# A change to a kernel

A Trainium2 kernel in raw Bass. Each change is traced through the code before it is run; then its result is given, and at the end why.

## The inputs

From the reference program:

~~~python
D_MODEL = 1024
BATCH = 1
SEQ = 1024
DEPTH = 2
D_MIX = D_MODEL
A_WIDTH = D_MIX // 2
A_GROUPS = 8
A_GDIM = A_WIDTH // A_GROUPS
CHUNK = 128
B_HEADS = 8
HEAD_DIM = (D_MIX - A_WIDTH) // B_HEADS
B_WIDTH = B_HEADS * HEAD_DIM
IDX_HEADS = 8
IDX_DIM = HEAD_DIM
TOPK_MAX = 256
Q_BLOCK = 128
ROPE_THETA = 10000.0
LN_EPS = 1e-5
ALPHA = (2.0 * DEPTH) ** 0.25
BETA = (8.0 * DEPTH) ** -0.25
SPLITS = (A_WIDTH, A_WIDTH, A_WIDTH, B_WIDTH, HEAD_DIM, HEAD_DIM, B_WIDTH,
          IDX_HEADS * IDX_DIM, IDX_DIM, IDX_HEADS)
D_IN = sum(SPLITS)
SPLIT_POINTS = tuple(int(p) for p in np.cumsum(SPLITS)[:-1])
DEPTH_2 = 1
GRID_W = 64
PLE_DIM = 256
ATT_HEADS = 8
ATT_KV_HEADS = 2
HEAD_DIM_2 = 128
DN_HEADS = 8
DN_DK = 128
DN_DV = 128
CONV_K = 5
CHUNK_2 = 64
EPS = 1e-6
ATT_W = ATT_HEADS * HEAD_DIM_2
KV_W = ATT_KV_HEADS * HEAD_DIM_2
DN_KW = DN_HEADS * DN_DK
DN_VW = DN_HEADS * DN_DV
_drawn_inputs = setup_inputs
def setup_inputs(seed=0):
    out = dict(first_inputs(seed))
    for name, value in second_inputs(seed + 1).items():
        if name != "x":
            out[name + "_2"] = value
    return out
def setup_inputs(seed=0):
    import zlib
    import numpy as np
    out = dict(_drawn_inputs(seed))
    spreads = {}
    factors = {'v_norm_g': 8.0,
     'v_norm_b': 8.0,
     'b_spatial': 8.0,
     'norm_pre_2': 2.885,
     'q_norm_2': 8.0,
     'k_norm_2': 8.0,
     'dn_norm_2': 21.26,
     'norm_post_2': 13.985,
     'ple_norm_2': 18.176}
    for name, (base, spread) in spreads.items():
        noise = np.random.default_rng([zlib.crc32(name.encode()), seed]).standard_normal(out[name].shape)
        drawn = base * np.exp(spread * noise) if base else spread * noise
        out[name] = __import__('jax').numpy.asarray(drawn.astype(out[name].dtype))
    for name, factor in factors.items():
        out[name] = (out[name] * factor).astype(out[name].dtype)
    return out
~~~

## The kernel

This version passes the check below. Parts that the changes do not touch are left out, as marked.

~~~python
from contextlib import ExitStack
import numpy as np
import concourse.bass as bass
from concourse import mybir
F32 = mybir.dt.float32
F32R = mybir.dt.float32r
I32 = mybir.dt.int32
U32 = mybir.dt.uint32
ALU = mybir.AluOpType
ACT = mybir.ActivationFunctionType
AX = mybir.AxisListType.X
P = 128
SEQ = 1024
D = 1024
NT = SEQ // P
KC = D // P
HALF = 512
# ... lines 18 to 21 left out
HEADS = 8
# ... lines 23 to 36 left out
D2 = 128
QH, KVH = 8, 2
# ... lines 39 to 43 left out
AQ0, AK0, AV0, AZ0, DQ0, DK0, DV0, DB0, DA0, DZ0, GA0, GN0, IN_W = O2
PLE = 256
HG = 4
# ... lines 47 to 76 left out
class Core:
    def __init__(self, nc, t, keep):
        self.nc, self.t, self.keep, self.n = nc, t, keep, 0
        self.sems = []
        self.out_stored = [nc.alloc_semaphore(f"out_stored{i}") for i in range(3)]
        self.ps = keep.enter_context(nc.psum_tensor("psum", [P, 8, HALF], F32))
    def sem(self, name):
        self.n += 1
        self.sems.append(self.nc.alloc_semaphore(f"{name}_{self.n}"))
        return self.sems[-1]
# ... lines 87 to 91 left out
    def sb(self, ctx, name, shape, dt=F32, side="left"):
        self.n += 1
        return ctx.enter_context(self.nc.sbuf_tensor(name, shape, dt, side=side))
class Layer:
    def __init__(self, k, ctx):
        l = k.layer
        self.qs = k.sb(ctx, f"qs_{l}", [P, HEADS, SEQ], F32R)
        self.ks = k.sb(ctx, f"ks_{l}", [P, 2, SEQ], F32R)
        self.val = k.sb(ctx, f"val_{l}", [P, NT, 2, HD])
        self.widx = k.sb(ctx, f"widx_{l}", [P, NT, HEADS])
        self.score = k.sb(ctx, f"score_{l}", [P, SC_OFF[-1]])
# ... lines 103 to 119 left out
class Conditioning:
    def __init__(self, k, jobs, wa, homes):
        self.k, self.jobs, self.bufs, self.acc, self.wa = k, jobs, len(wa), homes, wa
        self.pieces = KC * len(jobs)
        self.s_w = [k.sem(f"w_ada{i}") for i in range(len(wa))]
        self.s_zero, self.s_bias, self.s_acc, self.s_col, self.s_kept = (k.sem(n) for n in (
            "acc_zero", "bias_loaded", "accumulated", "mod_columns", "mod_kept"))
# ... lines 127 to 130 left out
    def load_bias(self, sp):
        sp.wait_ge(self.s_zero, 1)
        for acc, (l, part, width) in zip(self.acc, self.jobs):
            row = self.k.t["b_ada"][l:l + 1, part * D:part * D + width].rearrange("a (b q) -> a b q", q=P)
            sp.dma_start(acc[0:1], row).then_inc(self.s_bias, 16)
    def load(self, sp, r):
        j, kc = divmod(r, KC)
# ... lines 138 to 144 left out
        j, kc = divmod(r, KC)
# ... lines 146 to 163 left out
class FirstTile:
    def __init__(self, k, ctx, l):
        self.k, self.l = k, l
        self.w_qi = k.sb(ctx, f"w_qi_{l}", [P, KC, HALF], side="right")
        self.w_sm = k.sb(ctx, f"w_sm_{l}", [P, KC, SMALL], side="right")
        self.x = k.sb(ctx, f"x_first_{l}", [P, D], side="right")
        self.hf = k.sb(ctx, f"hf_first_{l}", [P, KC, P], side="right")
        self.st = k.sb(ctx, f"st_first_{l}", [P, 2, 6], side="right")
        self.mv = k.sb(ctx, f"mv_first_{l}", [P, 2], side="right")
        self.rs = k.sb(ctx, f"rstd_first_{l}", [P, 1], side="right")
        self.power = k.sb(ctx, f"power_first_{l}", [P, 1], side="right")
        (self.s_x, self.s_w, self.s_st, self.s_mv, self.s_pow, self.s_rstd, self.s_xn, self.s_xT, self.s_hf) = (
            k.sem(n) for n in ("first_loaded", "first_w_loaded", "first_stats", "first_mean_var", "first_pow", "first_rstd",
                               "first_xn", "first_xT", "first_hT"))
# ... lines 178 to 207 left out
        for kc in range(KC):
# ... lines 209 to 211 left out
class InputsAhead:
    def __init__(self, k, ctx):
        self.k = k
        self.w0 = k.sb(ctx, "fw0", [P, 2, KC, HALF], F32R, side="right")
        self.hs0 = k.sb(ctx, "fhs0", [P, 2, KC, P], F32R, side="right")
        self.x1 = k.sb(ctx, "fx1", [P, D], side="right")
        self.npre = k.sb(ctx, "npre", [P, KC], side="right")
        self.ss = k.sb(ctx, "fss_ahead", [P, 2], side="right")
        self.rs = k.sb(ctx, "frs_ahead", [P, 2], side="right")
        self.power = k.sb(ctx, "fpow_ahead", [P, 1], side="right")
        (self.s_np, self.s_sx, self.s_pow, self.s_rx, self.s_xn, self.s_xT, self.s_hf, self.s_hi, self.s_lo, self.s_st,
         self.s_whi, self.s_wlo) = (k.sem(n) for n in (
             "pre_norm_loaded", "ahead_squares", "ahead_pow", "ahead_rstd", "ahead_xn", "ahead_xT", "ahead_h_float",
             "ahead_h_hi", "ahead_h_lo", "ahead_h_stored", "ahead_w_hi", "ahead_w_lo"))
        self.s_x = [k.sem(f"ahead_x_loaded{i}") for i in range(2)]
        self.s_w = [k.sem(f"ahead_w_loaded{i}") for i in range(4)]
    def lend(self, stg):
        self.raw = [stg[i // 2][:, (i % 2) * HALF:(i % 2 + 1) * HALF] for i in range(4)]
# ... lines 230 to 269 left out
        for kc in range(KC):
# ... lines 271 to 275 left out
    def split(self, dve):
# ... lines 277 to 298 left out
        block = ctx.enter_context(nc.Block())
# ... lines 300 to 365 left out
def stage_index_inputs(k, l, x_in, h, first):
    nc, t, ps = k.nc, k.t, k.ps
    XB = 2
    with ExitStack() as ctx:
# ... lines 370 to 390 left out
        s_hf, s_hi, s_lo = k.sem("hT_float"), k.sem("hT_hi"), k.sem("hT_lo")
# ... lines 392 to 398 left out
        block = ctx.enter_context(nc.Block())
# ... lines 400 to 513 left out
        def _(dve):
# ... lines 515 to 553 left out
            def hi(n):
# ... lines 555 to 571 left out
def stage_select(k, l, h, block):
    nc, t, ps = k.nc, k.t, k.ps
    BLOCKS = range(FREE_BLOCKS, NT)
    NB = len(BLOCKS)
# ... lines 576 to 584 left out
    with ExitStack() as ctx:
        ring = h.qs[:, :, :].rearrange("p r (x n) -> p r x n", x=2)
        RING, STAGING, LEAD, TMP = HEADS, 3, 2, 4
# ... lines 588 to 591 left out
        tmp = [k.sb(ctx, f"ptmp{i}_{l}", [P, HALF]) for i in range(TMP)]
# ... lines 593 to 604 left out
        kept = k.sb(ctx, f"kept_{l}", [P, NB], U32)
# ... lines 606 to 608 left out
        s_w = [k.sem(f"w_loaded{i}") for i in range(STAGING)]
        s_st = [k.sem(f"stored{i}") for i in range(TMP)]
        s_hi, s_lo, s_used, s_mm, s_ev, s_pre = (k.sem(n) for n in (
# ... lines 612 to 754 left out
        def _(pool):
# ... lines 756 to 770 left out
            def step(bits, i, found):
                r = i if bits is HI_BITS else len(HI_BITS) + i
                last = i == len(bits) - 1
                following = bits[i + 1:i + 3] + [0.0, 0.0]
# ... lines 775 to 890 left out
        done.s_lo, done.slices = s_lo, PRE + SLICES
        done.s_ev, done.s_st, done.TMP = s_ev, s_st, TMP
    return done
def stage_attend(k, l, h, block, done, following):
# ... lines 895 to 902 left out
    with ExitStack() as ctx:
# ... lines 904 to 928 left out
        s_qk, s_msk, s_nm, s_exp, s_ri, s_T, s_pT, s_pv, s_km, s_zs, s_y, s_ch = (k.sem(n) for n in (
            "scores", "masked", "neg_max", "exps", "inverse_sums", "turned", "turned_kept", "values", "mix_kept",
            "z_times_values", "y_b", "dve_chain"))
        s_in, s_hi, s_lo, s_mv, s_rstd, s_vc, s_vg, s_vn, s_uz, s_wm, s_mix, s_pow = (k.sem(n) for n in (
# ... lines 933 to 1312 left out
        following.s_bst, following.s_ast, following.stores = s_bst, s_ast, NT // 2
        following.s_qk, following.scores, following.s_msk = s_qk, N, s_msk
        following.s_pv, following.values = s_pv, N // GH
        following.s_y, following.s_pT, following.turns = s_y, s_pT, turn_at[N]
class OutputAhead:
    LEAD, EARLY_W, STAGING = 3, 3, 4
    ORDER = (1, 2, 3, 0, 4, 5, 6, 7)
    STG_AT = 4 * (HEADS * SEQ + 2 * SEQ + NT * 2 * HD + NT * HEADS + SC_OFF[-1]) + 4 * (17408 + 512)
    def __init__(self, k, l, base):
        self.k, self.l, self.base = k, l, base
        self.stg = [k.nc.alloc_sbuf_tensor_at(f"ostg{i}_{l}", [P, D], F32, offset=base + self.STG_AT + 4 * D * i)
                    for i in range(self.EARLY_W)]
        self.SMALL_AT = self.STG_AT + 4 * D * self.EARLY_W
        self.yf = [k.nc.alloc_sbuf_tensor_at(f"oyf_early{i}_{l}", [P, KC, P], F32,
                                             offset=base + self.SMALL_AT + 256 + 4 * D * i) for i in range(self.LEAD)]
        self.s_wl = [k.sem(f"w_loaded{i}") for i in range(self.STAGING)]
        self.s_yl = [k.sem(f"early_y_loaded{i}") for i in range(self.LEAD)]
    def load_w(self, sp, slices):
        for kc in slices:
# ... lines 1332 to 1336 left out
def stage_first_output(k, l, x_in, x_out, first, ahead, block, begun):
    nc, t, ps = k.nc, k.t, k.ps
    with ExitStack() as ctx:
        w = k.sb(ctx, f"w_out_{l}", [P, 2, KC, D], F32R)
        STAGING, LEAD, SLOTS, ORDER = begun.STAGING, begun.LEAD, 4, begun.ORDER
# ... lines 1342 to 1557 left out
def stage_attention_inputs(k, a, ahead):
# ... lines 1559 to 1565 left out
    SLICES, STAGING = CH * KC, 4
    with ExitStack() as ctx:
# ... lines 1568 to 1570 left out
        hs = [ahead.hs0, k.sb(ctx, "fhs1", [P, 2, KC, P], F32R)]
# ... lines 1572 to 1592 left out
        s_w = [k.sem(f"w_loaded{i}") for i in range(STAGING)]
        s_st = [k.sem(f"h_stored{i}") for i in range(2)]
        block = ctx.enter_context(nc.Block())
        def unit(n, c):
            return UNITS.index((n, c))
        def last(n):
# ... lines 1599 to 1602 left out
        def _(sp):
            win = t["w_in_2"][0].rearrange("(k p) n -> p k n", p=P)
# ... lines 1605 to 1833 left out
def stage_dense_attention(k, a, branch):
# ... lines 1835 to 1839 left out
    with ExitStack() as ctx:
# ... lines 1841 to 1850 left out
        s_qk, s_nm, s_exp, s_ri, s_row, s_rk, s_T, s_pT, s_lo, s_pv, s_o, s_ch = (k.sem(n) for n in (
# ... lines 1852 to 1857 left out
        block = ctx.enter_context(nc.Block())
# ... lines 1859 to 1992 left out
        def _(dve):
# ... lines 1994 to 2015 left out
            for m in range(KVH):
                dve.wait_ge(s_khi, m + 1)
                dve.tensor_tensor(ks[:, 1, m, :], a.kT[:, m, :], ks[:, 0, m, :].bitcast(F32),
                                  ALU.subtract).then_inc(s_klo, 1)
# ... lines 2020 to 2032 left out
class BranchAhead:
    def __init__(self, k, mem_at):
        row = 4 * SEQ
        at = k.nc.alloc_sbuf_tensor_at
        self.h = [at("ahead_bh_hi", [P, SEQ], F32R, offset=mem_at), at("ahead_bh_lo", [P, SEQ], F32R, offset=mem_at + KC * row)]
# ... lines 2038 to 2043 stand in the diff
        self.ms = [k.sb(ctx, f"mms{i}", [P, 2, KC, P], F32R, side="right") for i in range(self.TILES)]
        self.w0 = k.sb(ctx, "mw0", [P, 2, D], F32R, side="right")
        self.s_mhi, self.s_mlo = k.sem("mix_hi_ahead"), k.sem("mix_lo_ahead")
def stage_branch(k, yT, w_branch, gate_off, silu_off, mix_out, y_in=None, mix_in=None, ahead=None, conv=None, first=None):
    nc, t, ps = k.nc, k.t, k.ps
    tag = "n" if mix_in is not None else "a"
    kinds = [(what, c) for what in ("silu", "gate", "branch") for c in range(2)]
    GATED = 4
    RING, STAGING, LEAD, TMP, U = 4, 3, 2, 3, 8
    SLICES = len(kinds) * KC
    DONE = 1 if first else 0
    with ExitStack() as ctx:
        hs = k.sb(ctx, f"bhs{tag}", [P, 2, KC, SEQ], F32R)
        mixT = k.sb(ctx, f"bmix{tag}", [P, KC, SEQ])
# ... lines 2058 to 2064 stand in the diff
        s_hi, s_lo, s_hhi, s_hlo, s_yhi, s_ylo = (k.sem(n) for n in ("w_hi", "w_lo", "hT_hi", "hT_lo", "y_hi", "y_lo"))
        s_used, s_mm, s_act, s_sm, s_in, s_mul, s_add, s_st = (k.sem(n) for n in (
            "slice_used", "projected", "activated", "silu_used", "mix_loaded", "multiplied", "mixed", "stored"))
        s_chi, s_clo = k.sem("conv_hi_ahead"), k.sem("conv_lo_ahead")
        block = ctx.enter_context(nc.Block())
        def loads(n, ring):
            return 16 * (n // ring + 1 - (1 if first and n % ring == 0 else 0))
# ... lines 2072 to 2075 left out
            else:
                eng.wait_ge(s_mm, U * (c + 1))
        @block.sync
# ... lines 2079 to 2084 stand in the diff
                if c == 0:
                    if kc >= 2 + DONE:
                        sp.wait_ge(s_hlo, kc - 1 - DONE)
                    sp.dma_start(hst[kc % 2][:, :], t["hTd"][:, kc, :]).then_inc(s_h[kc % 2], 16)
                if n >= STAGING + DONE:
                    sp.wait_ge(s_lo, n - STAGING + 1 - DONE)
                off = {"silu": silu_off, "gate": gate_off, "branch": 0}[what]
                off += part * HALF
                src = (wbr if what == "branch" else win)[:, kc, off:off + HALF]
                sp.dma_start(stg[n % STAGING][:, :], src).then_inc(s_w[n % STAGING], 16)
                if c == 0 and y_in is not None:
                    sp.dma_start(yT[:, kc, :], y_in[:, kc, :]).then_inc(s_y[kc // 4], 16)
                if conv and c == GATED + 1 and kc == 0:
                    for i in range(2):
                        sp.dma_start(hst[i][:, :].rearrange("p (c n) -> p c n", c=KC),
                                     win[:, :, DK0 + i * D2:DK0 + (i + 1) * D2]).then_inc(s_h[i], 16)
                if conv and c == GATED + 1 and kc == 3:
                    sp.wait_ge(s_clo, 1)
                    sp.dma_start(hst[0][:, :], t["hTd"][:, 0, :]).then_inc(s_h[0], 16)
                if mix_in is not None and c == GATED and kc == KC - 1:
                    sp.wait_ge(s_ylo, KC)
                    sp.dma_start(yT[:, :, :], mix_in).then_inc(s_in, 16)
# ... lines 2107 to 2113 stand in the diff
            for f in range(KC):
                sp.wait_ge(s_add, 2 * f + 2)
                sp.dma_start(mix_out[:, f, kept:], mixT[:, f, kept:]).then_inc(s_st, 16)
            sp.wait_ge(s_st, 16 * KC)
        @block.tensor
        def _(pe):
            for n in range(SLICES):
                c, kc = divmod(n, KC)
                if c == 0 and kc >= DONE:
                    pe.wait_ge(s_hlo, kc + 1 - DONE)
                if c == GATED:
                    pe.wait_ge(s_ylo, kc + 1)
                if n >= DONE:
                    pe.wait_ge(s_lo, n + 1 - DONE)
                w = ring[:, n % RING] if n >= DONE else first.w[:, :, :]
# ... lines 2129 to 2145 left out
        def _(act):
            def activate(c):
                what, part = kinds[c]
                for m in range(U):
# ... lines 2150 to 2152 left out
                    if what == "silu":
                        if u >= TMP:
                            act.wait_ge(s_sm, u - TMP + 1)
                        act.activation(tmp[u % TMP][:, :], ps[:, m, :], ACT.Silu).then_inc(s_act, 1)
# ... lines 2157 to 2159 left out
            for n in range(DONE, SLICES):
                act.wait_ge(s_w[n % STAGING], loads(n, STAGING))
                if n >= RING:
                    wait_slice(act, n - RING)
                act.activation(ring[:, n % RING, 0, :], stg[n % STAGING][:, :], ACT.Copy).then_inc(s_hi, 1)
                c, kc = divmod(n - LEAD, KC)
                if 0 <= c < GATED and kc == KC - 1:
                    activate(c)
# ... lines 2168 to 2174 stand in the diff
                    act.wait_ge(s_add, 8 if g == 0 else 15)
                    for n in range(ahead.TILES):
                        act.activation(ahead.ms[n][:, 0, 4 * g:4 * g + 4, :], mixT[:, 4 * g:4 * g + 4, n * P:(n + 1) * P],
                                       ACT.Copy).then_inc(ahead.s_mhi, 1)
        @block.gpsimd
        def _(pool):
            for n in range(DONE, SLICES):
                c, kc = divmod(n, KC)
                if c == 0:
                    pool.wait_ge(s_hhi, kc + 1 - DONE)
                    pool.tensor_tensor(hs[:, 1, kc, :], hst[kc % 2][:, :], hs[:, 0, kc, :].bitcast(F32),
                                       ALU.subtract).then_inc(s_hlo, 1)
                if c == GATED:
                    pool.wait_ge(s_yhi, kc + 1)
                    pool.tensor_tensor(hs[:, 1, kc, :], yT[:, kc, :], hs[:, 0, kc, :].bitcast(F32),
                                       ALU.subtract).then_inc(s_ylo, 1)
                pool.wait_ge(s_hi, n + 1 - DONE)
                pool.tensor_tensor(ring[:, n % RING, 1, :], stg[n % STAGING][:, :], ring[:, n % RING, 0, :].bitcast(F32),
                                   ALU.subtract).then_inc(s_lo, 1)
            if ahead:
# ... lines 2195 to 2208 stand in the diff
                f, half = divmod(u, 2)
                if y_in is not None and u % U == 0:
                    dve.wait_ge(s_y[u // U], 64)
                dve.wait_ge(s_act, u + 1)
                dst = yT[:, f, half * HALF:(half + 1) * HALF]
                dve.tensor_tensor(dst, dst, tmp[u % TMP][:, :], ALU.mult).then_inc(s_sm, 1)
            dve.wait_ge(s_sm, 2 * U)
            for kc in range(KC):
                wait_slice(dve, (GATED - 1) * KC + kc)
                dve.tensor_copy(hs[:, 0, kc, :], yT[:, kc, :]).then_inc(s_yhi, 1)
            def mix_low(g):
                for n in range(ahead.TILES):
                    dve.wait_ge(ahead.s_mhi, ahead.TILES * g + n + 1)
                    dve.tensor_tensor(ahead.ms[n][:, 1, 4 * g:4 * g + 4, :], mixT[:, 4 * g:4 * g + 4, n * P:(n + 1) * P],
                                      ahead.ms[n][:, 0, 4 * g:4 * g + 4, :].bitcast(F32),
                                      ALU.subtract).then_inc(ahead.s_mlo, 1)
# ... lines 2225 to 2250 left out
class ConvAhead:
    ROWS, LB = 4 * 3 * HG * D2, 4 * 2 * 16 * HG * 16
    def __init__(self, k, mem_at):
        self.h = k.nc.alloc_sbuf_tensor_at("ahead_h", [P, 2, SEQ], F32R, offset=mem_at + self.ROWS)
        self.w = k.nc.alloc_sbuf_tensor_at("ahead_w", [P, 2, 2, KC * D2], F32R, offset=mem_at + self.ROWS + self.LB)
class Scan:
    def __init__(self, k, ctx, hg):
        def pair(name, *shape):
            return [k.sb(ctx, f"{name}{r}_{hg}", [P, *shape], side="right") for r in range(2)]
        if hg == 0:
            self.jws = k.nc.alloc_sbuf_tensor_at("jws", [P, 2, KC, HG * P // (2 * KC)], F32R,
                                                 offset=k.nc.sbuf_top - 4 * HG * P)
        self.gap = pair("dgap", HG, P)
        self.md = pair("dmd", HG, P)
        self.NLT = pair("dnlt0_", HG, P)
        self.AT = pair("dat0_", HG, P)
        self.NLx = k.sb(ctx, f"dnlx_{hg}", [P, HG, P], side="right")
        self.Lb = k.sb(ctx, f"dlb0_{hg}", [P, 2, 16, HG, 16], side="right")
        self.rows = k.sb(ctx, f"drows_{hg}", [P, 3, HG * D2], side="right")
        self.Rb = [self.rows[:, r].rearrange("p (h q) -> p h q", h=HG) for r in range(2)]
        self.NLT1 = [self.rows[:, 2].rearrange("p (h q) -> p h q", h=HG),
                     k.sb(ctx, f"dnlt1_{hg}", [P, HG, P], side="right")[:, :, :]]
        self.Tc = k.sb(ctx, f"dtc_{hg}", [P, 2, HG, 16], side="right")
        self.part = k.sb(ctx, f"dpart_{hg}", [P, 2, HG, 15], side="right")
        self.subs = 0
        self.s_ti, self.s_sub, self.s_solved = (k.sem(n) for n in ("Tc_init", "subst", "solved"))
        (self.s_relu, self.s_dk, self.s_md, self.s_nbd, self.s_G, self.s_QK, self.s_NLT, self.s_NLx,
         self.s_AT) = (k.sem(n) for n in ("relu", "decay", "masked_decay", "scaled_decay", "G", "QK", "NLT", "NLx",
                                          "AT"))
        self.s_R = [k.sem(f"cum_row{r}") for r in range(2)]
        self.s_bk = [k.sem(f"blocks_stored{r}") for r in range(2)]
        self.s_Lb = [k.sem(f"blocks_loaded{i}") for i in range(2)]
# ... lines 2283 to 2308 left out
def substitute(dve, sc, lb, st, part_of):
    Tc, part = sc.Tc, sc.part
    for m in part_of:
# ... lines 2312 to 2323 left out
        if m == 14:
            dve.engine_nop().then_inc(sc.s_solved, 1)
def stage_conv(k, hg, hs, d, sc, ahead, block):
    nc, t, ps = k.nc, k.t, k.ps
    C = 3 * HG
    PAD = CONV // 2
# ... lines 2330 to 2334 left out
    with ExitStack() as ctx:
        decays = hg == 0
# ... lines 2337 to 2340 left out
            return kc // 2 + (1 if kc % 2 or not ahead else 0)
        wst = [sc.Lb[:, i].rearrange("p m h i -> p (m h i)").rearrange("p (c n) -> p c n", c=KC) for i in range(2)]
# ... lines 2343 to 2349 stand in the diff
        if decays:
            jws = sc.jws
# ... lines 2352 to 2366 left out
        raw = [k.sb(ctx, f"craw{i}_{hg}", [P, SEQ + 2 * PAD]) for i in range(2)]
# ... lines 2368 to 2376 left out
        s_w = [k.sem(f"w_loaded{i}") for i in range(2)]
        s_h = [k.sem(f"hT_loaded{i}") for i in range(STAGING)]
# ... lines 2379 to 2384 left out
        last = Store()
        @block.sync
        def _(sp):
            win = t["w_in_2"][0].rearrange("(k p) n -> p k n", p=P)
            def load_w(c):
                x, h = column(c)
                off = (DQ0, DK0, DV0)[x] + (hg * HG + h) * D2
                if c - BASE >= 2:
                    sp.wait_ge(s_wlo, c - BASE - 1)
                sp.dma_start(wst[c % 2][:, :, :], win[:, :, off:off + D2]).then_inc(s_w[c % 2], 16)
            def prepare_decays():
                sp.dma_start(jw, win[:, :, DB0:DZ0]).then_inc(s_jin, 16)
# ... lines 2397 to 2409 left out
            for i, kc in enumerate(CHUNKS):
                if not ahead and kc == 1:
# ... lines 2412 to 2418 stand in the diff
                    load_w(2)
                if kc == 3:
                    sp.dma_start(taps5[:, :, :], t["conv_w_2"][0].rearrange("c (x n) -> c x n", x=3)
                                 [:, :, hg * HG * D2:(hg + 1) * HG * D2]).then_inc(s_in, 16)
                    if decays:
                        prepare_decays()
            for c in range(3 if ahead else 2, C):
                load_w(c)
                if c == 8:
                    if decays:
                        store_rows()
                    load_rows()
            for st in range(2):
                for r in range(2):
                    load_row(sp, t, sc, hg, st + 1, r)
                sp.wait_ge(sc.s_NLT, 2 * st + 1)
# ... lines 2435 to 2743 left out
            pool.wait_ge(s_pc, HG + 3)
        @block.vector
# ... lines 2746 to 2752 stand in the diff
                    dve.tensor_tensor(ws[kc][:, 1], wst[kc][:, :, :], ws[kc][:, 0].bitcast(F32),
                                      ALU.subtract).then_inc(s_wlo, 1)
                if kc % 2:
                    dve.wait_ge(s_hhi, i + 1)
                    dve.tensor_tensor(hs[:, 1, kc, :], hst[i % STAGING], hs[:, 0, kc, :].bitcast(F32),
                                      ALU.subtract).then_inc(s_hlo[1], 1)
# ... lines 2759 to 2762 left out
            def convolve(c):
# ... lines 2764 to 2766 left out
                r = raw[c % 2]
# ... lines 2768 to 2828 left out
            for c in range(C - 1):
# ... lines 2830 to 2833 left out
                if decays and c == 3:
                    soft_decays()
                if decays and c == 4:
# ... lines 2837 to 2847 left out
                if c == 9:
                    for r in range(2):
                        attend(r)
                    substitute(dve, sc, sc.Lb, 0, range(0, 10))
            substitute(dve, sc, sc.Lb, 0, range(10, 15))
# ... lines 2853 to 2859 stand in the diff
    with ExitStack() as ctx:
        def pair(name, *shape):
            return [k.sb(ctx, f"{name}{r}_{hg}", [P, *shape]) for r in range(2)]
# ... lines 2863 to 2868 stand in the diff
        T = pair("dti", HG, P)
        X = pair("dx", HG, P)
        Lb = [sc.Lb, k.sb(ctx, f"dlb1_{hg}", [P, 2, 16, HG, 16])]
# ... lines 2872 to 2876 left out
        odT = pair("dodT", HG, P)
# ... lines 2878 to 2889 left out
        (s_m, s_S0, s_wide, s_turn, s_Xp, s_X, s_Y, s_mg, s_last, s_KS, s_QS, s_rhs,
         s_P, s_new, s_AV, s_KV, s_o, s_Ss, s_S, s_kTs, s_qTs, s_kds, s_ch) = (k.sem(n) for n in names)
        s_dk, s_md, s_nbd, s_G, s_QK, s_NLT, s_NLx, s_AT = (
            sc.s_dk, sc.s_md, sc.s_nbd, sc.s_G, sc.s_QK, sc.s_NLT, sc.s_NLx, sc.s_AT)
        s_bk, s_ti, s_solved = sc.s_bk, sc.s_ti, sc.s_solved
# ... lines 2895 to 2900 stand in the diff
            return 1 <= st < NT
        def tile_of(st, r):
# ... lines 2903 to 2918 left out
        def halves(r):
            lo, hi = slice(0, 64), slice(64, P)
            return (lo, hi) if r == 0 else (hi, lo)
# ... lines 2922 to 2926 left out
        def _(sp):
            def store_normed(st):
                i = st - NORMED[0]
# ... lines 2930 to 2935 stand in the diff
                    sp.wait_ge(s_qTs, u - 1)
                sp.dma_start(ecR[r][:, :, :].rearrange("p h q -> p (h q)"), row_of(t["ecT"], hg, tile_of(st, r), r)).then_inc(s_ec[r], 16)
            sp.wait_ge(last.s_mm, 2 * (last.column + 1))
            sp.dma_start(merge[:, :, :], t["c_merge"]).then_inc(s_m, 16)
            for r in range(2):
                load_blocks(sp, t, sc, 1, r, Lb[1])
            for r in range(2):
                load_ec(0, r)
            for now in TIMES:
# ... lines 2945 to 2947 left out
                if now >= 0 and ahead(now + 2):
                    sp.wait_ge(s_NLT, 2 * (now + 2) + 1)
# ... lines 2950 to 2955 left out
                if now >= 0 and ahead(now + 2):
                    sp.wait_ge(s_solved, now + 1)
                    for r in range(2):
                        load_blocks(sp, t, sc, now + 2, r, Lb[(now + 2) % 2])
                if now == 0:
# ... lines 2961 to 2969 stand in the diff
        def _(pe):
            def gram(st, r):
                u = 2 * st + r
                if u == 4:
                    pe.wait_ge(last.s_raw, 2 * (last.column + 1))
                else:
                    pe.wait_ge(s_NLT, u)
# ... lines 2977 to 2979 left out
                if u > 4:
                    pe.wait_ge(s_AT, u)
# ... lines 2982 to 2984 left out
            def queries(r):
                pe.wait_ge(s_NLT, 2 + r + 1)
# ... lines 2987 to 3005 left out
            def last_left(st):
                for r in range(2):
                    pe.wait_ge(s_half, 2 * st + r + 1)
                for h in range(HG):
                    for r in range(2):
                        lo, hi = halves(r)
# ... lines 3012 to 3014 left out
            def last_right(st):
                for r in range(2):
                    pe.wait_ge(s_X, 3 * 2 * st + 4 + r + 1)
                for h in range(HG):
                    for r in range(2):
                        lo, hi = halves(r)
# ... lines 3021 to 3124 left out
        def _(act):
# ... lines 3126 to 3142 left out
            def keep_x(st, r, s):
# ... lines 3144 to 3149 left out
                if s == 2:
                    lo, hi = halves(r)
                    act.activation(X[r][hi, :, lo], lbank(r)[hi, :, lo], ACT.Copy).then_inc(s_X, 1)
                else:
                    act.activation(low(X[r], r, s), low(lbank(r), r, s), ACT.Copy).then_inc(s_X, 1)
            def merge_half(st, r):
                act.wait_ge(s_mg, 4 * st + 2 + r + 1)
                for b in (0, 64):
                    lo, hi = slice(b, b + 32), slice(b + 32, b + 64)
                    rows, cs = (lo, hi) if r == 0 else (hi, lo)
                    ins = act.activation(TT[st % 3][r][rows, :, cs], lbank(r)[rows, :, cs], ACT.Copy)
                ins.then_inc(s_half, 1)
            def merge_last(st, r):
                act.wait_ge(s_Y, 3 * 2 * st + 4 + r + 1)
                lo, hi = halves(r)
                act.activation(TT[st % 3][r][lo, :, hi], lbank(r)[lo, :, hi], ACT.Copy).then_inc(s_last, 1)
            def square(st):
                i = st - NORMED[0]
                for r in range(2):
                    act.wait_ge(s_o, 2 * st + r + 1)
                    if i:
# ... lines 3171 to 3176 stand in the diff
                for r in range(2):
                    act.wait_ge(s_oT, 2 * i + r + 1)
                    if i:
                        act.wait_ge(s_ost[r], 16 * i)
                    act.activation(odT[r][:, :, :], gbank(r), ACT.Copy, scale=wn[:, 0:1]).then_inc(s_ok, 1)
            for now in TIMES[:-1]:
                prep, inv, scan = ahead(now + 3), on(now), on(now - 1)
                if now == -1:
                    decay(2, 0)
                    decay(2, 1)
                    last.keep(last.column - 1)
                    continue
                if now == 0:
# ... lines 3190 to 3193 left out
                    last.silu(last.column)
# ... lines 3195 to 3230 left out
                if inv:
                    merge_last(now, 0)
# ... lines 3233 to 3238 stand in the diff
            square(NT - 1)
            keep_normed(NT - 2)
            keep_normed(NT - 1)
        @block.gpsimd
        def _(pool):
# ... lines 3244 to 3248 left out
            def set_norm():
                pool.wait_ge(last.s_T, 2 * HG)
# ... lines 3251 to 3279 left out
            def widen(st, r):
# ... lines 3281 to 3283 left out
                if r == 1 and st:
                    pool.wait_ge(s_Xp, 3 * 2 * (st - 1) + 4 + r + 1)
# ... lines 3286 to 3289 left out
            def scale_rows(st, r):
# ... lines 3291 to 3297 left out
                    return
                if st:
# ... lines 3300 to 3305 stand in the diff
                    pool.wait_ge(last.s_mm, 2 * (last.column + 1))
                    widen(0, 0)
# ... lines 3308 to 3310 left out
                if now == 0:
                    clear(S, s_S0)
                    pool.wait_ge(last.s_cv, last.column + 1)
# ... lines 3314 to 3324 left out
                        start_blocks(now + 2)
                if inv:
# ... lines 3327 to 3332 stand in the diff
            link = chainer(dve, s_ch)
            def turn_first(st, r):
                u = 2 * st + r
                dve.wait_ge(s_wide, u + 1)
                if r == 0 and st:
                    dve.wait_ge(s_Xp, 3 * 2 * (st - 1) + 4 + r + 1)
# ... lines 3339 to 3342 left out
            def decayed(st, r):
# ... lines 3344 to 3346 left out
                if st >= 3:
                    dve.wait_ge(s_Xp, 3 * 2 * (st - 3) + 4 + r + 1)
# ... lines 3349 to 3490 left out
def stage_mix_out(k, x3, wg, kept):
    nc, t, ps = k.nc, k.t, k.ps
    THREE = ((0, 0), (0, 1), (1, 0))
    LEAD, SLOTS, STAGING, SLICES = kept.TILES, 4, 3, 2 * KC
    FIRST = 2
    with ExitStack() as ctx:
# ... lines 3497 to 3501 left out
        tmp = k.sb(ctx, "mtmp", [P, D])
# ... lines 3503 to 3505 left out
        s_np, s_mhi, s_mlo, s_whi, s_wlo, s_mm, s_ss, s_rs, s_y, s_x3, s_pc = (k.sem(n) for n in (
# ... lines 3507 to 3510 left out
        s_w = [k.sem(f"w_loaded{i}") for i in range(STAGING)]
        block = ctx.enter_context(nc.Block())
# ... lines 3513 to 3549 left out
        def _(pe):
            def part(n, kc, half):
                for x, (a, b) in enumerate(THREE):
                    at = slice(half * HALF, (half + 1) * HALF)
# ... lines 3554 to 3634 left out
def stage_ple(k, x3, wg):
# ... lines 3636 to 3638 left out
    with ExitStack() as ctx:
# ... lines 3640 to 3650 left out
        s_w, s_pn, s_p, s_whi, s_wlo, s_pT, s_phi, s_plo, s_xT, s_xhi, s_xlo = (k.sem(n) for n in (
# ... lines 3652 to 3655 left out
        block = ctx.enter_context(nc.Block())
# ... lines 3657 to 3825 left out
def second_block(k, inputs, early):
    t = k.t
    with ExitStack() as att:
        a = Store()
        with ExitStack() as qkv:
            branch_ahead = BranchAhead(k, k.nc.sbuf_base)
# ... lines 3832 to 3836 left out
            conv_ahead = ConvAhead(k, k.nc.sbuf_top - 4 * QH * SEQ)
            a.oT = k.sb(att, "attT", [P, QH, SEQ], side="right")
            stage_dense_attention(k, a, branch_ahead)
        stage_branch(k, a.oT, t["w_br_att_2"], GA0, silu_off=AZ0, mix_out=t["mixd"],
# ... lines 3841 to 3846 stand in the diff
        d.cum = k.sb(delta, "d_cum", [P, 2, NT, DH])
        d.ed = k.sb(delta, "d_ed", [P, 2, NT, DH])
        d.et = k.sb(delta, "d_et", [P, 2, NT, DH])
        d.beta = k.sb(delta, "d_beta", [P, 2, NT, DH])
        d.nbeta = k.sb(delta, "d_nbeta", [P, 2, NT, DH])
        with ExitStack() as heads:
# ... lines 3853 to 3858 stand in the diff
                with ExitStack() as early:
                    sc = Scan(k, early, hg)
# ... lines 3861 to 3874 stand in the diff
        stage_mix_out(k, x3, wg, kept)
        mixing.close()
        stage_ple(k, x3, wg)
_INS = ["x", "c", "positions", "w_ada", "b_ada", "w_in", "v_norm_g", "v_norm_b", "w_spatial", "b_spatial",
        "w_out", "ln_g", "ln_b", "p_2", "norm_pre_2", "w_in_2", "q_norm_2", "k_norm_2", "conv_w_2", "a_log_2",
        "dt_bias_2", "dn_norm_2", "w_br_att_2", "w_br_dn_2", "w_out_2", "norm_post_2", "w_ple_proj_2",
# ... lines 3881 to 3886 left out
def declare(nc, arrays):
# ... lines 3888 to 3890 left out
    for n, shape in (("x1", (SEQ, D)), ("x2", (SEQ, D)), ("pj", (4, P, NT, HALF)),
                     ("pj_zbT", (P, 4, SEQ)), ("yTd", (P, KC, SEQ)), ("mixd", (P, KC, SEQ)), ("mixd2", (P, KC, SEQ)), ("hTd", (P, KC, SEQ)), ("od", (P, DH, SEQ))):
# ... lines 3893 to 3901 left out
~~~

## The check

Each version is built for the chip and then run in the instruction-level simulator with its race detector on. The run must end, and the outputs must be finite and agree with the reference within bounds. A version can fail by a data race, a semaphore race, a deadlock, NaN or inf, wrong values, a read of memory that it has not written, or a refusal by the build. The simulator fills memory that was never written with NaN and refuses most reads of bytes that still belong to an earlier tile.

## Change 1, to the kernel above

~~~diff
--- before.py
+++ after.py
@@ -2038,6 +2038,17 @@
         self.h_in = at("ahead_bh_in", [P, SEQ], F32, offset=mem_at + 4 * row)
         self.w_in = at("ahead_bw_in", [P, HALF], F32, offset=mem_at + 5 * row)
         self.w = at("ahead_bw", [P, 2, HALF], F32R, offset=mem_at + (KC - 1) * row)
+        self.w_chunk = KC - 1
+class DeltaBranchAhead:
+    W_CHUNK = 6
+    def __init__(self, k, mem_at, lo_at):
+        row = 4 * SEQ
+        at = k.nc.alloc_sbuf_tensor_at
+        self.lo_at, self.w_chunk = lo_at, self.W_CHUNK
+        self.h = [at("next_bh_hi", [P, SEQ], F32R, offset=mem_at), at("next_bh_lo", [P, SEQ], F32R, offset=lo_at)]
+        self.w_in = at("next_bw_in", [P, HALF], F32, offset=mem_at + 2 * row)
+        self.h_in = at("next_bh_in", [P, SEQ], F32, offset=mem_at + 5 * row)
+        self.w = at("next_bw", [P, 2, HALF], F32R, offset=mem_at + self.W_CHUNK * row)
 class MixAhead:
     TILES = 3
     def __init__(self, k, ctx):
@@ -2058,7 +2069,11 @@
         ring = k.sb(ctx, f"bring{tag}", [P, RING, 2, HALF], F32R)
         stg = [k.sb(ctx, f"bstg{tag}{i}", [P, HALF]) for i in range(STAGING)]
         hst = [k.sb(ctx, f"bhst{tag}{i}", [P, SEQ]) for i in range(2)]
-        tmp = [k.sb(ctx, f"btmp{tag}{i}", [P, HALF]) for i in range(TMP)]
+        tmp = [k.sb(ctx, f"btmp{tag}{i}", [P, HALF]) for i in range(TMP - 1)]
+        if mix_in is not None:
+            assert nc.sbuf_base == first.lo_at
+            k.sb(ctx, "bh_lo_held", [P, SEQ])
+        tmp.append(k.sb(ctx, f"btmp{tag}{TMP - 1}", [P, HALF]))
         s_w = [k.sem(f"w_loaded{i}") for i in range(STAGING)]
         s_h = [k.sem(f"hT_loaded{i}") for i in range(2)]
         s_y = [k.sem(f"y_loaded{i}") for i in range(2)]
@@ -2079,6 +2094,8 @@
         def _(sp):
             win = t["w_in_2"][0].rearrange("(k p) n -> p k n", p=P)
             wbr = w_branch[0].rearrange("(k p) n -> p k n", p=P)
+            for kc in range(DONE if y_in is not None else 0):
+                sp.dma_start(yT[:, kc, :], y_in[:, kc, :]).then_inc(s_y[kc // 4], 16)
             for n in range(DONE, SLICES):
                 c, kc = divmod(n, KC)
                 what, part = kinds[c]
@@ -2107,7 +2124,7 @@
             if ahead:
                 for half in range(2):
                     n = SLICES + half
-                    sp.wait_ge(s_lo, n - STAGING + 1)
+                    sp.wait_ge(s_lo, n - STAGING + 1 - DONE)
                     sp.dma_start(stg[n % STAGING][:, :], k.t["w_out_2"][0, 0:P, half * HALF:(half + 1) * HALF]
                                  ).then_inc(s_w[n % STAGING], 16)
             kept = ahead.TILES * P if ahead else 0
@@ -2168,7 +2185,7 @@
             if ahead:
                 for half in range(2):
                     n = SLICES + half
-                    act.wait_ge(s_w[n % STAGING], 16 * (n // STAGING + 1))
+                    act.wait_ge(s_w[n % STAGING], loads(n, STAGING))
                     act.activation(ahead.w0[:, 0, half * HALF:(half + 1) * HALF], stg[n % STAGING][:, :],
                                    ACT.Copy).then_inc(s_hi, 1)
                 for g in range(2):
@@ -2195,14 +2212,14 @@
                 for half in range(2):
                     n = SLICES + half
                     at = slice(half * HALF, (half + 1) * HALF)
-                    pool.wait_ge(s_hi, n + 1)
+                    pool.wait_ge(s_hi, n + 1 - DONE)
                     pool.tensor_tensor(ahead.w0[:, 1, at], stg[n % STAGING][:, :], ahead.w0[:, 0, at].bitcast(F32),
                                        ALU.subtract).then_inc(s_lo, 1)
         @block.vector
         def _(dve):
             for kc in range(DONE, KC):
                 dve.wait_ge(s_h[kc % 2], loads(kc, 2))
-                if first and kc == KC - 1:
+                if first and kc == first.w_chunk:
                     dve.wait_ge(s_used, 1)
                 dve.tensor_copy(hs[:, 0, kc, :], hst[kc % 2][:, :]).then_inc(s_hhi, 1)
             for u in range(2 * U):
@@ -2343,7 +2360,8 @@
         ws = [k.sb(ctx, f"cws{i}_{hg}", [P, 2, KC, D2], F32R) for i in range(2)]
         free = d.vtok[:, :, :, :].rearrange("p n h d -> p (n h d)")
         STAGING = 3
-        hst = [free[:, i * SEQ:(i + 1) * SEQ] for i in range(STAGING)]
+        HELD = 0 if decays else 2
+        hst = [free[:, (i + 1 if HELD else i) % STAGING * SEQ:((i + 1 if HELD else i) % STAGING + 1) * SEQ] for i in range(STAGING)]
         sq = free[:, (HG - 1) * SEQ:HG * SEQ]
         sqq = free[:, 0:SEQ]
         rows = free[:, 2 * SEQ:2 * SEQ + 2 * P].rearrange("p (x q) -> p x q", x=2)
@@ -2412,7 +2430,8 @@
                     load_w(1)
                 if i >= STAGING:
                     sp.wait_ge(s_hlo[CHUNKS[i - STAGING] % 2], low_count(CHUNKS[i - STAGING]))
-                sp.dma_start(hst[i % STAGING], t["hTd"][:, kc, :]).then_inc(s_h[i % STAGING], 16)
+                if i >= HELD:
+                    sp.dma_start(hst[i % STAGING], t["hTd"][:, kc, :]).then_inc(s_h[i % STAGING], 16)
                 if ahead and i == 5:
                     sp.wait_ge(s_first, 1)
                     sp.wait_ge(s_copied, 1)
@@ -2746,7 +2765,8 @@
         def _(dve):
             link = chainer(dve, s_ch)
             for i, kc in enumerate(CHUNKS):
-                dve.wait_ge(s_h[i % STAGING], 16 * (i // STAGING + 1))
+                if i >= HELD:
+                    dve.wait_ge(s_h[i % STAGING], 16 * (i // STAGING + (0 if i % STAGING < HELD else 1)))
                 dve.tensor_copy(hs[:, 0, kc, :], hst[i % STAGING]).then_inc(s_hhi, 1)
                 if not ahead and kc < 2:
                     dve.wait_ge(s_whi, kc + 1)
@@ -2853,7 +2873,7 @@
             last.convolve = convolve
         last.column, last.s_mm, last.s_raw, last.s_cv, last.s_T, last.s_vk = C - 1, s_mm, s_raw, s_cv, s_T, s_vk
     return last
-def stage_delta(k, hg, d, sc, block, last):
+def stage_delta(k, hg, d, sc, block, last, following):
     nc, t, ps = k.nc, k.t, k.ps
     h0 = hg * HG
     B16 = P // BLK
@@ -2863,6 +2883,7 @@
         merge = k.sb(ctx, f"merge_{hg}", [P, 2, P])
         ecR = pair("decrow", HG, P)
         gap, md, NLx = sc.gap, sc.md, sc.NLx
+        spare = nc.sbuf_base
         NLT = [sc.NLT, sc.NLT1, pair("dnlt2_", HG, P)]
         AT = [sc.AT] + [pair(f"dat{i}_", HG, P) for i in range(1, 4)]
         TT = [pair(f"dtt{i}_", HG, P) for i in range(3)]
@@ -2895,6 +2916,17 @@
         s_half, s_X0 = k.sem("half_merged"), k.sem("X_zero")
         s_ec = [k.sem(f"ec_row{r}") for r in range(2)]
         TIMES = range(-1, NT + 1)
+        s_nl = [k.sem(f"next_loaded{i}") for i in range(3)]
+        s_nc, s_nhi, s_nlo = k.sem("next_chunks_loaded"), k.sem("next_hi"), k.sem("next_lo")
+        if hg == 0:
+            w_next = [nc.alloc_sbuf_tensor_at(f"next_cw{i}", [P, KC * D2], F32, offset=spare + 4 * KC * D2 * i) for i in range(2)]
+            h_next = Lb[1][:, 0].rearrange("p m h i -> p (m h i)")
+            split = ((w_next[0][:, :], following.w[:, 0, 0], following.w[:, 0, 1]),
+                     (w_next[1][:, :], following.w[:, 1, 0], following.w[:, 1, 1]),
+                     (h_next, following.h[:, 0], following.h[:, 1]))
+        else:
+            split = ((following.w_in[:, :], following.w[:, 0], following.w[:, 1]),
+                     (following.h_in[:, :], following.h[0][:, :], following.h[1][:, :]))
         def on(st):
             return 0 <= st < NT
         def ahead(st):
@@ -2930,6 +2962,25 @@
                 for r in range(2):
                     sp.wait_ge(s_ok, 2 * i + r + 1)
                     sp.dma_start(t["od"][:, h0:h0 + HG, tk(st, r)], odT[r][:, :, :]).then_inc(s_ost[r], 16)
+            def load_next():
+                win = t["w_in_2"][0].rearrange("(k p) n -> p k n", p=P)
+                if hg == 0:
+                    sp.wait_ge(s_Xp, 6 * (NT - 2))
+                    sp.wait_ge(s_AV, 2 * (NT - 2))
+                    for i in range(2):
+                        off = DK0 + (HG + i) * D2
+                        sp.dma_start(split[i][0].rearrange("p (c n) -> p c n", c=KC), win[:, :, off:off + D2]).then_inc(s_nl[i], 16)
+                    sp.wait_ge(s_solved, NT)
+                    sp.dma_start(split[2][0], t["hTd"][:, 0, :]).then_inc(s_nl[2], 16)
+                    sp.wait_ge(s_rhs, 2 * (NT - 2))
+                    free = d.vtok[:, :, :, :].rearrange("p n h d -> p (n h d)")
+                    for i in range(2):
+                        sp.dma_start(free[:, (i + 1) * SEQ:(i + 2) * SEQ], t["hTd"][:, i + 1, :]).then_inc(s_nc, 16)
+                else:
+                    sp.wait_ge(s_kds, 2 * (NT - 2))
+                    sp.dma_start(split[0][0], win[:, 0, DZ0:DZ0 + HALF]).then_inc(s_nl[0], 16)
+                    sp.wait_ge(s_rhs, 2 * (NT - 2))
+                    sp.dma_start(split[1][0], t["hTd"][:, 0, :]).then_inc(s_nl[1], 16)
             def load_ec(st, r):
                 u = 2 * st + r
                 if st:
@@ -2961,9 +3012,13 @@
                     sp.wait_ge(last.s_vk, HG)
                     sp.dma_start(wn[:, :], t["dn_norm_2"].rearrange("a d -> d a"),
                                  allow_slow_non_contiguous=True).then_inc(s_wn, 16)
+                if now == NT - 1:
+                    load_next()
                 if now - 2 in NORMED:
                     store_normed(now - 2)
             store_normed(NT - 1)
+            if hg == 0:
+                sp.wait_ge(s_nc, 32)
             for r in range(2):
                 sp.wait_ge(s_ost[r], 16 * len(NORMED))
         @block.tensor
@@ -3171,6 +3226,14 @@
                         act.wait_ge(s_sum, 2 * (i - 1) + r + 1)
                     act.activation(sq[r][:, :], d.o[:, tile_of(st, r), :, :].rearrange("p h d -> p (h d)"),
                                    ACT.Square).then_inc(s_sq, 1)
+            def next_hi():
+                act.wait_ge(s_solved, NT)
+                act.wait_ge(s_NLT, 2 * NT)
+                act.wait_ge(s_AT, 2 * NT)
+                act.wait_ge(s_kds, 2 * (NT - 1))
+                for i, (raw, hi, lo) in enumerate(split):
+                    act.wait_ge(s_nl[i], 16)
+                    act.activation(hi, raw, ACT.Copy).then_inc(s_nhi, 1)
             def keep_normed(st):
                 i = st - NORMED[0]
                 act.wait_ge(s_wn, 16)
@@ -3233,6 +3296,8 @@
                     merge_last(now, 1)
                 if prep:
                     weigh(now + 3, 1)
+                if now == NT - 1:
+                    next_hi()
                 if now - 2 in NORMED:
                     keep_normed(now - 2)
             square(NT - 2)
@@ -3300,6 +3365,10 @@
                     pool.wait_ge(s_KV, u - 1)
                 pool.tensor_tensor(kds[r][:, :, :], d.ktok[:, tile_of(st, r), :, :], bc(cols(d.ed, st, r), 2, D2),
                                    ALU.mult).then_inc(s_kds, 1)
+            def next_lo():
+                for i, (raw, hi, lo) in enumerate(split):
+                    pool.wait_ge(s_nhi, i + 1)
+                    pool.tensor_tensor(lo, raw, hi.bitcast(F32), ALU.subtract).then_inc(s_nlo, 1)
             for now in TIMES:
                 prep, sub, inv = ahead(now + 3), on(now + 1), on(now)
                 if now == -1:
@@ -3327,6 +3396,8 @@
                     scale_rows(now, 1)
                 if now == 0:
                     set_norm()
+                if now == NT - 1:
+                    next_lo()
             norm_factor(NT - 1)
         @block.vector
         def _(dve):
@@ -3841,6 +3912,7 @@
                      conv=conv_ahead, first=branch_ahead)
     k.recycle_semaphores()
     mixing = ExitStack()
+    LO_AT = 4 * (SEQ * 2 * KC + SEQ * KC + 4 * 2 * HALF + 3 * HALF + 2 * SEQ + 2 * HALF)
     with ExitStack() as delta:
         d = Store()
         d.g = k.sb(delta, "d_g", [P, 2, NT, DH])
@@ -3853,6 +3925,7 @@
             d.rq = k.sb(heads, "d_rq", [P, HG, NT])
             d.qT = k.sb(heads, "d_qT", [P, HG, SEQ])
             d.kT = k.sb(heads, "d_kT", [P, HG, SEQ])
+            tok_at = k.nc.sbuf_base
             d.ktok = k.sb(heads, "d_ktok", [P, NT, HG, D2])
             d.vtok = k.sb(heads, "d_vtok", [P, NT, HG, D2])
             for hg in range(DH // HG):
@@ -3861,14 +3934,18 @@
                     with k.nc.Block() as block:
                         with ExitStack() as conv:
                             hs = k.sb(conv, f"hTs_{hg}", [P, 2, KC, SEQ], F32R)
-                            last = stage_conv(k, hg, hs, d, sc, conv_ahead if hg == 0 else None, block)
+                            last = stage_conv(k, hg, hs, d, sc, conv_ahead, block)
                         with ExitStack() as scan:
                             d.o = k.sb(scan, f"d_o_{hg}", [P, NT, HG, D2])
-                            stage_delta(k, hg, d, sc, block, last)
+                            if hg:
+                                branch_ahead = DeltaBranchAhead(k, tok_at, tok_at + LO_AT)
+                            stage_delta(k, hg, d, sc, block, last, branch_ahead if hg else conv_ahead)
                 k.recycle_semaphores()
         odT = k.sb(delta, "odT", [P, DH, SEQ])
+        k.sb(delta, "od_pad", [P, (tok_at - k.nc.sbuf_base) // 4])
         kept = MixAhead(k, mixing)
-        stage_branch(k, odT, t["w_br_dn_2"], GN0, silu_off=DZ0, y_in=t["od"], mix_in=t["mixd"], mix_out=t["mixd2"], ahead=kept)
+        stage_branch(k, odT, t["w_br_dn_2"], GN0, silu_off=DZ0, y_in=t["od"], mix_in=t["mixd"], mix_out=t["mixd2"], ahead=kept,
+                     first=branch_ahead)
     with ExitStack() as out:
         x3 = k.sb(out, "x3", [P, NT, D])
         wg = k.sb(out, "pwg", [P, 2, KC, D], F32R)
~~~

### Trace

1. The hunks in order.
   - `BranchAhead` gains `w_chunk`. The new `DeltaBranchAhead` places hi, lo, raw and weight tensors by address.
   - `stage_branch` puts `bh_lo_held` before the last `tmp`, issues the chunk 0 `y_in` load up front, and applies `- DONE` or `loads` to the two `w_out_2` slices. It waits `s_used` at `first.w_chunk`.
   - `stage_conv` gets `HELD`, a rotated `hst`, and two skipped loads.
   - `stage_delta` gets `spare`, `split`, `s_nl`, `s_nc`, `s_nhi`, `s_nlo`, `load_next`, `next_hi` and `next_lo`.
   - `second_block` gets `LO_AT`, `tok_at`, `od_pad`, `conv_ahead` for both head groups, and `first=branch_ahead`.

2. Assert `nc.sbuf_base == first.lo_at`. `LO_AT` in words is 16384 (hs) + 8192 (mixT) + 4096 (ring) + 1536 (stg) + 2048 (hst) + 1024 (two tmp) = 33280, or 133120 bytes. These are exactly the left allocations before `bh_lo_held`. `od_pad` must bring the base to `tok_at`: `d.rq` is 128 bytes, `d.qT` plus `d.kT` are 32768, and `odT` is 32768, so the pad is 32 words. It is positive, and the assert holds.

3. Space in `stage_branch`. The six `d_` tensors take 3072 bytes, rq/odT 32896, and the stage 65536 + 32768 + 16384 + 6144 + 8192 + 6144 + 4096 = 139264. The left sum is 175232 above the base. `MixAhead` on the right is 24576 + 8192 = 32768. The total is 208000 against about 212992 (the Trainium skill's SBUF page gives 208 KiB usable). That leaves 4992 bytes for the kernel-wide base, whose size is in omitted lines.

4. Weight staging counts with both `first` and `ahead`. `SLICES` is 48 and slices run from 1. For n = 48, `s_w[0]` has received n = 3, 6, ..., 48, 16 loads, so 256; `loads(48, 3)` is 16 * (16 + 1 - 1) = 256. For n = 49, `s_w[1]` has 17 loads and `loads` gives 272. SP waits `s_lo` at 48 - 3 + 1 - 1 = 45, which is slice 45 done in slot 0. Pool waits `s_hi` 48: 47 slices plus the first half. All agree.

5. Chunk staging. `s_h[0]` first carries kc = 2, and `loads(2, 2)` = 16. kc = 3 waits `s_hlo` 1, the low of chunk 1. `s_y[0]` gets kc = 0 from the new line and kc = 1..3 from the loop, making 64 as the vector wait expects.

6. Does `first.w` survive until slice 0 uses it? It sits at row 6 of `tok_at`, 4096 bytes, which is `hs[:, 0, 6]`. Vector waits `s_used` 1 at kc = 6, and slice 0 needs no later chunk, so no cycle arises. `h[0]` at row 0 is `hs[:, 0, 0]`, rewritten only after `wait_slice(dve, (GATED - 1) * KC + kc)`. The raw rows 2 and 5 are dead by then.

7. The low half is no longer at row 8, where `hs[:, 1, 0]` lies. Would the tensor queue read the wrong place? Its operand choice is in omitted lines 2129 to 2145. `h` is kept as a two-entry list beside `w`, and the visible `first.w[:, :, :]` shows reads by that object. Nothing printed contradicts a read of `first.h`; this stays an unseen line.

8. What lies under `lo_at` during the delta stage? Relative to the end of `d.o` it is 133120 - 49152 = 83968 bytes up. The listed stage tensors reach about 54 KiB, with several omitted ones above. The right stack of `Scan` is 35808 bytes, so its bottom is near 177184; `lo_at` ends at 173184 plus the base. The complete list is omitted. The write follows `s_solved`, `s_NLT`, `s_AT` and `s_kds` waits through `s_nhi`.

9. `w_next` in head group 0. `spare` is where `dnlt2_` starts: two 2048-byte tiles, then `dat1_`, two more. So `w_next[0]` covers NLT slot 2 (last step 5) and `w_next[1]` AT slot 1 (steps 1 and 5). `s_Xp` 36 closes steps 0 to 5 of the first; `s_AV` 12 closes the second. Steps 8 and 9 do not exist. `h_next` is half of `Lb[1]`, 1024 words, last used by substitution of step 7; `s_solved` 8 closes it.

10. `conv_ahead` targets. The `Scan` stack from the top is gap 4096, md 4096, NLT 4096, AT 4096, NLx 2048, Lb 8192, rows 6144. `mem_at` is top - 32768, the start of rows. So `h` is exactly Lb, and `w` covers NLx, AT, NLT, md and the lower gap. Is NLT slot 0 (step 6) still read? `next_hi` follows `merge_last(7, 1)` on the scalar queue, which waits the last `s_Y` of step 7, after the step 6 inversion. AT slot 0 last serves step 4, under `s_AV` 12 via `s_nl[0]`. md and gap end with `s_AT` 16 and `s_NLT` 16.

11. vtok and ktok. A tile is 512 words, so words 1024 to 3071 are tiles 2 to 5. The two directions (tile st and 7 - st, as the halves imply) leave tiles 6, 7, 1, 0 for steps 6 and 7, and `s_rhs` 12 covers 0 to 5. For group 1, `w_in` is ktok tile 4, under `s_kds` 12. `h[0]` covers ktok tiles 0 and 1, needing all kds: the wait is 14. `scale_rows` has a `return` before kds, consistent with no kds on step 7, though its condition is omitted. `following.w` covers vtok tiles 4 and 5; kds u = 13 waits `s_KV` 12, which follows the rhs of steps 0 to 5.

12. Held chunks in group 1. `hst` becomes offsets 1, 2, 0, and `load_next` fills offsets 1 and 2 with chunks 1 and 2. With chunk 0 supplied by `ahead`, i = 0, 1 are kc 1, 2. Waits: i = 2 16, i = 3 16, i = 4 16, i = 5 32, i = 6 32; the increments match. SP waits `s_nc` 32 before the Block ends. `rows` at offset 2 belongs to the decays of group 0. The weight columns `DK0 + (HG + i) * D2` match `load_w`'s offset with hg = 1, x = 1.

13. Could `load_next` block the stage? At now = 7 `load_next` waits only on steps up to 5 and on substitution 7, all from iterations up to 6. `next_hi` waits those loads and kds 14, and `next_lo` waits `next_hi`. `store_normed(5)` needs scalar work after `next_hi`, which needs nothing later from SP. No cycle.

14. Legality: the activation and Pool subtract use SBUF fp32 or float32r only, and shapes agree: 1024 against 1024, 512 against 512.

15. No printed line leads to a failure. The riskiest new access is the hi write into `ktok` tile 0 at `tok_at`, closed by `act.wait_ge(s_kds, 2 * (NT - 1))` if kds ends at step 6. Residual doubt rests on the omitted `lo_at` neighbours, the base size and the tensor operand. The forecast is a pass.

Verdict before the run: it passes the check (chance of passing: 77 in 100).

### Result

The version passed the check. It also gave the right result on a Trainium2 chip.

## Why change 1 passed

A near version deadlocked:

~~~text
DeadlockException: Deadlock detected!
simulate(): machine quiescent with 19 timeline(s) still parked — deadlock:
  core 0 I-30337: parked on SemWait { wait: SyncWait { sync_type: semaphore, id: 124, ant_name: Some("mixed_1046"), wait_mode: sem_ge_imm, wait_value: Some(10), wait_reg: None }, receive_overhead_ns: 0 }
  core 0 I-31819: parked on SemWait { wait: SyncWait { sync_type: semaphore, id: 105, ant_name: Some("w_loaded0_1027"), wait_mode: sem_ge_imm, wait_value: Some(272), wait_reg: None }, receive_overhead_ns: 8 }
[cut]
~~~

From that version to this one:

~~~diff
--- before.py
+++ after.py
@@ -2125,5 +2125,5 @@
                 for half in range(2):
                     n = SLICES + half
-                    sp.wait_ge(s_lo, n - STAGING + 1)
+                    sp.wait_ge(s_lo, n - STAGING + 1 - DONE)
                     sp.dma_start(stg[n % STAGING][:, :], k.t["w_out_2"][0, 0:P, half * HALF:(half + 1) * HALF]
                                  ).then_inc(s_w[n % STAGING], 16)
@@ -2186,5 +2186,5 @@
                 for half in range(2):
                     n = SLICES + half
-                    act.wait_ge(s_w[n % STAGING], 16 * (n // STAGING + 1))
+                    act.wait_ge(s_w[n % STAGING], loads(n, STAGING))
                     act.activation(ahead.w0[:, 0, half * HALF:(half + 1) * HALF], stg[n % STAGING][:, :],
                                    ACT.Copy).then_inc(s_hi, 1)
@@ -2213,5 +2213,5 @@
                     n = SLICES + half
                     at = slice(half * HALF, (half + 1) * HALF)
-                    pool.wait_ge(s_hi, n + 1)
+                    pool.wait_ge(s_hi, n + 1 - DONE)
                     pool.tensor_tensor(ahead.w0[:, 1, at], stg[n % STAGING][:, :], ahead.w0[:, 0, at].bitcast(F32),
                                        ALU.subtract).then_inc(s_lo, 1)
~~~

The easiest place to break was the pair of `w_out_2` halves after the slice loop. The new call passes `first` together with `ahead`, so `DONE` is 1 and slice 0 is never staged.

For n = 48, `s_w[0]` receives the loads n = 3, 6, ..., 48: 16 loads, or 256. `loads(n, STAGING)` asks 16 * (16 + 1 - 1) = 256. The near version's `16 * (n // STAGING + 1)` asks 272, which is exactly the printed wait on `w_loaded0_1027`. The scalar queue then never makes `ahead.ms`. The wait for 10 on `mixed_1046` is likely SP's `2 * f + 2` at f = 4, downstream of vector work behind `ahead.s_mhi`; the message does not name its engine.

The Pool line has a fault of its own. `s_hi` ends at 47 + 2 = 49, and the old `n + 1` asks 50 for n = 49. With only the scalar line corrected, Pool would still park (not run). The new `n + 1 - DONE` asks 48 and 49.

The kernel before the change was protected because the call with `ahead=kept` passed no `first`: `DONE` was 0 and slice 0 did increment. The rule, from the code and the message: a threshold above every increment is never met.

The trace in hindsight. Step 4 decided it: it counted 256 for `s_w[0]`, 272 for `s_w[1]`, and a Pool wait of 48 for the first half, all right on recount; it did not write out the 49 of the second half. Steps 7, 8, 11 and 12 rested in part on left-out lines: the tensor operand, the unlisted stage tensors, the condition of the `return` in `scale_rows`, and `CHUNKS`. The pass settles for the check that the low half is read where it was put, that the kernel-wide base fits in the 4992 bytes which step 3 left for it, and that the held chunks survive. The separate chip run gave the right result.

To carry over. When a call first combines two optional modes, one of which skips a loop's first trip, recount every semaphore threshold after the loop against the increments actually issued.
